# A change to a kernel

A Trainium2 kernel in raw Bass. Each change is traced through the code before it is run; then its result is given, and at the end why.

## The inputs

From the reference program:

~~~python
D_MODEL = 1024
BATCH = 1
SEQ = 256
DEPTH = 2
GRID_W = 64
CTX_LEN = 256
NA_HEADS = 8
NA_HEAD_DIM = 64
NA_WIDTH = NA_HEADS * NA_HEAD_DIM
NA_KR_MAX = 8
NA_KC = 16
SC_WIDTH = D_MODEL - NA_WIDTH
SC_CONV_W = 3
IN_WIDTH = 3 * NA_WIDTH + 3 * SC_WIDTH
CONF_CONV_W = 31
N_EXPERTS = 16
N_GROUPS = 4
EXPERTS_PER_GROUP = N_EXPERTS // N_GROUPS
TOP_K = 2
EXPERT_FF = 512
N_EVEN = (DEPTH + 1) // 2
N_ODD = DEPTH // 2
EPS = 1e-6
kernel_name = "hybrid_natten_shortconv_conformer_grouped_moe_dit"
SPLITS = [NA_WIDTH, 2 * NA_WIDTH, 3 * NA_WIDTH, 3 * NA_WIDTH + SC_WIDTH, 3 * NA_WIDTH + 2 * SC_WIDTH]
_drawn_inputs = setup_inputs
def setup_inputs(seed: int = 0) -> dict:
    key = jax.random.key(seed)
    ks = iter(jax.random.split(key, 32))
    nrm = lambda shape, s: jax.random.normal(next(ks), shape, jnp.float32) * s
    d = D_MODEL
    return {
        "x": nrm((BATCH, SEQ, d), 1.0),
        "c": nrm((BATCH, d), 1.0),
        "ctx": nrm((BATCH, CTX_LEN, d), 1.0),
        "c_ctx": nrm((d,), 1.0),
        "norm1_g": 1.0 + nrm((DEPTH, d), 0.02),
        "norm2_g": 1.0 + nrm((DEPTH, d), 0.02),
        "w_mod": nrm((DEPTH, d, 6 * d), 0.5 * d ** -0.5),
        "b_mod": nrm((DEPTH, 6 * d), 0.02),
        "na_w_in": nrm((N_EVEN, d, IN_WIDTH), d ** -0.5),
        "na_rpb": nrm((N_EVEN, NA_HEADS, 2 * NA_KR_MAX - 1, 2 * NA_KC - 1), 0.02),
        "sc_conv_w": nrm((N_EVEN, SC_CONV_W, SC_WIDTH), SC_CONV_W ** -0.5),
        "ab_w_out": nrm((N_EVEN, d, d), d ** -0.5),
        "cf_pw1_w": nrm((N_ODD, d, 2 * d), d ** -0.5),
        "cf_pw1_b": nrm((N_ODD, 2 * d), 0.02),
        "cf_dw_w": nrm((N_ODD, CONF_CONV_W, d), CONF_CONV_W ** -0.5),
        "cf_dw_b": nrm((N_ODD, d), 0.02),
        "cf_ln_g": 1.0 + nrm((N_ODD, d), 0.02),
        "cf_ln_b": nrm((N_ODD, d), 0.02),
        "cf_pw2_w": nrm((N_ODD, d, d), d ** -0.5),
        "cf_pw2_b": nrm((N_ODD, d), 0.02),
        "router_w": nrm((d, N_EXPERTS), d ** -0.5),
        "router_b": nrm((N_EXPERTS,), 0.01),
        "moe_w1": nrm((DEPTH, N_EXPERTS, d, EXPERT_FF), d ** -0.5),
        "moe_w3": nrm((DEPTH, N_EXPERTS, d, EXPERT_FF), d ** -0.5),
        "moe_w2": nrm((DEPTH, N_EXPERTS, EXPERT_FF, d), EXPERT_FF ** -0.5),
        "final_g": 1.0 + nrm((d,), 0.02),
    }
def setup_inputs(seed=0):
    import zlib
    import numpy as np
    out = dict(_drawn_inputs(seed))
    spreads = {}
    factors = {'na_rpb': 64.0,
     'cf_pw1_b': 5.407,
     'cf_ln_g': 16.992,
     'cf_ln_b': 7.218,
     'cf_pw2_b': 13.894,
     'final_g': 8.093}
    for name, (base, spread) in spreads.items():
        noise = np.random.default_rng([zlib.crc32(name.encode()), seed]).standard_normal(out[name].shape)
        drawn = base * np.exp(spread * noise) if base else spread * noise
        out[name] = __import__('jax').numpy.asarray(drawn.astype(out[name].dtype))
    for name, factor in factors.items():
        out[name] = (out[name] * factor).astype(out[name].dtype)
    return out
~~~

## The kernel

This version passes the check below. Parts that the changes do not touch are left out, as marked.

~~~python
from contextlib import ExitStack
import concourse.bass as bass
from concourse import mybir
F32 = mybir.dt.float32
F32R = mybir.dt.float32r
I32 = mybir.dt.int32
ALU = mybir.AluOpType
ACT = mybir.ActivationFunctionType
AX = mybir.AxisListType
P = 128
D = 1024
KC = D // P
SEQ = 256
CTX = 256
NT = SEQ // P
HALF = 512
GRID_W = 64
ROWS = SEQ // GRID_W
HEADS = 8
DH = 64
NA = HEADS * DH
# ... lines 22 to 24 left out
TAPS = 31
# ... lines 26 to 28 left out
PER_GROUP = EXPERTS // GROUPS
FF = 512
FC = FF // P
TILES = GROUPS + 1
EPS = 1e-6
UNIT = 1024
RAW = 8
SPL = 6
BLOCK = 256
# ... lines 38 to 41 left out
MODS = 12
C_ID, C_TRI, C_ROW, C_SLOT, C_MASK, C_PRIO = 0, P, 2 * P, 2 * P + TILES * P, 2 * P + TILES * P + TILES, 0
C_PRIO = C_MASK + GRID_W
C_FLIP = C_PRIO + GROUPS
# ... lines 46 to 53 stand in the diff
    out = []
    for e in range(PER_GROUP):
        out += [(e, "w1"), (e, "w3")]
        if e:
            out.append((e - 1, "w2"))
    return out + [(PER_GROUP - 1, "w2")]
def first_stream():
    out = []
    def mod(v):
        out.extend(("mod", v, k) for k in range(KC))
# ... lines 64 to 70 stand in the diff
            w(name, c0, width)
# ... lines 72 to 84 stand in the diff
    del out[-2 * 3 - 2:]
# ... lines 86 to 98 left out
FIRST = first_stream()
# ... lines 100 to 105 left out
SECOND_W = W_FIRST + GROUPS * W_GROUP
# ... lines 107 to 114 left out
PER = {
# ... lines 116 to 134 left out
    def __init__(self, L, g, sems, spill=None, spill_raw=None):
        self.L, self.g, self.sems, self.spill, self.spill_raw = L, g, sems, spill, spill_raw
    def wait(self, eng, name, k):
        per, base = (f(self.L) for f in PER[name])
# ... lines 139 to 144 left out
    def sem(self, name):
        return (self.sems if self.spill is None else self.spill)[name]
# ... lines 147 to 149 left out
            eng.wait_ge(self.sems["raw_in"][u % RAW], self.g * (16 * TURN_UNITS[self.L] // RAW) + 16 * (u // RAW + 1))
# ... lines 151 to 154 left out
        return (self.sems["raw_in"] if self.spill is None else self.spill_raw)[u % RAW]
    def stream(self):
        return TURN[self.L] if self.spill is None else TURN[1]
def program(nc, x, c, ctx, c_ctx, norm1_g, norm2_g, w_mod, b_mod, na_w_in, na_rpb, sc_conv_w, ab_w_out,
            cf_pw1_w, cf_pw1_b, cf_dw_w, cf_dw_b, cf_ln_g, cf_ln_b, cf_pw2_w, cf_pw2_b, router_w, router_b,
            moe_w1, moe_w3, moe_w2, final_g, consts, bias_scratch, out):
    with ExitStack() as stack:
        def sb(name, shape, dt=F32):
            return stack.enter_context(nc.sbuf_tensor(name, shape, dt))
        def sem(name):
            return stack.enter_context(nc.semaphore(name))
        raw = sb("raw", [P, RAW, UNIT])
        whi = sb("whi", [P, SPL, UNIT], F32R)
        wlo = sb("wlo", [P, SPL, UNIT], F32R)
        xres = sb("xres", [P, NT, D])
        mods_at = nc.sbuf_base
        mods = sb("mods", [P, 6 * D])
        g2keep = sb("g2keep", [P, D])
        acc = sb("acc", [P, 2, UNIT])
        gB = sb("gB", [P, D])
        cst = sb("cst", [P, C_N])
        ones = sb("ones", [P, P])
        zero = sb("zero", [P, 1])
        cols = sb("cols", [P, R_N])
        dwT = sb("dwT", [P, KC, TAPS])
        rw = sb("rw", [P, KC, EXPERTS])
        rb = sb("rb", [P, EXPERTS])
        stat = sb("stat", [P, 3, 4])
# ... lines 183 to 187 left out
        def at(name, shape, kb, dt=F32, base=None):
            n = 4
            for s in shape[1:]:
                n *= s
            where = (arena if base is None else base) + int(kb * 1024)
            assert base is not None or int(kb * 1024) + n <= room, (name, kb, room)
            return nc.alloc_sbuf_tensor_at(name, shape, dt, offset=where)
        hThi = at("hThi", [P, 2, KC, SEQ], 0, F32R)
        hTlo = at("hTlo", [P, 2, KC, SEQ], 16, F32R)
# ... lines 197 to 207 stand in the diff
        qT = at("qT", [P, 4, SEQ], 48)
# ... lines 209 to 212 left out
        catLo = at("catLo", [P, KC, SEQ], 0, F32R, base=mods_at)
# ... lines 214 to 253 left out
        ytmp2 = at("ytmp2", [P, 2, BLOCK], 8)
# ... lines 255 to 260 stand in the diff
        pw2b_in = sem("pw2b_in")
        raw_in = [sem(f"raw_in{i}") for i in range(RAW)]
        w_rounded = sem("w_rounded")
        unit_done = sem("unit_done")
        w_used = sem("w_used")
        gb_in = sem("gb_in")
        g_folded = sem("g_folded")
        acc_clear = sem("acc_clear")
        acc_in = [sem("acc_in0"), sem("acc_in1")]
        mod_spread = sem("mod_spread")
        mod_copied = sem("mod_copied")
        mod_diag_set = sem("mod_diag_set")
# ... lines 273 to 281 stand in the diff
        h_set = sem("h_set")
        h_T = sem("h_T")
        hT_rounded = sem("hT_rounded")
        hT_rest = sem("hT_rest")
# ... lines 286 to 364 left out
        def _(eng):
# ... lines 366 to 368 left out
            def load_dense(stream, u0):
                for i, unit in enumerate(stream):
                    u = u0 + i
                    free(u)
                    if unit[0] == "mod":
                        _, v, k = unit
                        layer, v = divmod(v, 6)
                        eng.dma_start(raw[:, u % RAW, :], w_mod[layer, k * P:(k + 1) * P, v * D:(v + 1) * D]) \
                           .then_inc(raw_in[u % RAW], 16)
                    else:
                        _, name, c0, h = unit
                        eng.dma_start(dense(raw, u), w_dram[name][:, 4 * h:4 * h + 4, c0:c0 + BLOCK]) \
                           .then_inc(raw_in[u % RAW], 16)
            order = expert_order()
            def load_turn(tn, group):
                for pos, (kind, j) in enumerate(tn.stream()):
# ... lines 385 to 389 left out
                    src = table[tn.L, bass.ds(group * PER_GROUP + e, 1)]
                    if name == "w2":
                        src = src[0, q * P:(q + 1) * P, :]
                        dst = raw[:, slot, :]
                    else:
                        src = src[0].rearrange("(k p) n -> p k n", p=P)[:, 2 * q:2 * q + 2, :]
                        dst = raw[:, slot, :].rearrange("p (k n) -> p k n", k=2)
                    eng.dma_start(dst, src).then_inc(tn.loaded_sem(pos), 16)
# ... lines 398 to 400 left out
            def load_spill(L):
# ... lines 402 to 404 left out
                with eng.If(over > 0):
                    tn = spill_turn(L)
                    load_turn(tn, group)
                    tn.wait(eng, "unit_done", W_GROUP)
# ... lines 409 to 418 stand in the diff
            load_experts(1)
# ... lines 420 to 425 left out
        def _(eng):
            nc.gpsimd.memset(ones[:], 1.0).then_inc(ones_set, 1)
            nc.gpsimd.memset(zero[:], 0.0).then_inc(zero_set, 1)
            nc.gpsimd.memset(rpbt[:], 0.0).then_inc(rpb_set, 1)
            def clear(b, slot, width, src, spread_before):
# ... lines 431 to 445 stand in the diff
            eng.wait_ge(rpb_in, 16 * HEADS)
            eng.dma_start(bias_scratch, rpbt[:]).then_inc(rpb_out, 16)
# ... lines 448 to 457 stand in the diff
                    tile_done(eng, 11)
                if h >= 2:
                    eng.wait_ge(scores, 2 * (h - 1))
                for t in range(NT):
                    for half in range(2):
                        r = 2 * t + half
                        src = bass.AP(tensor=bias_scratch.tensor, offset=(h * 7 + 3 - r) * P,
                                      ap=[[1, GRID_W], [P, ROWS], [1, GRID_W]])
                        dst = bias[half * GRID_W:(half + 1) * GRID_W, h % 2, t, :].rearrange("p (r c) -> p r c", r=ROWS)
                        eng.dma_start(dst, src).then_inc(bias_in[h % 2], 16)
                eng.wait_ge(bias_in[h % 2], 64 * (h // 2 + 1))
                full = bias[:, h % 2].rearrange("p t (r c) -> p (t r) c", r=ROWS)
                mask = cst[:, C_MASK:C_MASK + GRID_W].unsqueeze(1).broadcast_to([P, NT * ROWS, GRID_W])
                nc.gpsimd.tensor_tensor(full, full, mask, ALU.add).then_inc(bias_masked, 1)
# ... lines 472 to 474 left out
                    clear_later(8)
# ... lines 476 to 489 stand in the diff
            def round_dense(u, n):
                eng.wait_ge(raw_in[u % RAW], 16 * (u // RAW + 1))
                if n >= SPL:
                    eng.wait_ge(w_used, n - SPL + 1)
                A.copy(whi[:, n % SPL, :], raw[:, u % RAW, :]).then_inc(w_rounded, 1)
            def round_turn(tn, pos, j):
                tn.loaded(eng, pos)
                tn.wait(eng, "w_used", j - SPL + 1)
# ... lines 498 to 504 stand in the diff
                A.copy(mcols[:, (b - 6) * KC:(b - 5) * KC], ps[:, 6 + b % 2, 0:KC]).then_inc(mod_copied, 1)
            def norm(n, srcs, dsts):
                for i, (s, d) in enumerate(zip(srcs, dsts)):
                    A.activation(d, s, ACT.Square, accum_out=stat[:, 0, i:i + 1]).then_inc(squares, 1)
                eng.wait_ge(meansq, n)
                A.activation(stat[:, 2, 0:len(srcs)], stat[:, 1, 0:len(srcs)], ACT.Sqrt).then_inc(root, 1)
            units = [(u, unit) for u, unit in enumerate(FIRST)]
            dense_units = [u for u, unit in units if unit[0] == "w"]
            pending = iter(list(enumerate(dense_units)))
            def round_upto(k):
                for n, u in pending_list[:]:
                    if n < k:
# ... lines 517 to 555 stand in the diff
                A.copy(kT[:, n, :], ps[:, n % 4, :]).then_inc(proj_taken, 1)
                if n % 2 == 1:
                    round_upto(6 + n + 1)
            for n in range(8):
                blk, tile = n // 4, n % 4
                tile_done(eng, 4 + n)
                A.copy(vv[:, tile, blk * BLOCK:(blk + 1) * BLOCK], ps[:, n % 4, 0:BLOCK]).then_inc(proj_taken, 1)
# ... lines 563 to 583 left out
            for n in range(16 + 1):
# ... lines 585 to 598 left out
                if n >= 1:
# ... lines 600 to 603 left out
                    A.copy(probT[:, m % 2], ps[:, m % 2, :].rearrange("p (k n) -> p k n", k=4)).then_inc(probT_set, 1)
                    if m % 4 == 3:
                        hp = m // 4
                        eng.wait_ge(attended, m + 1)
                        A.copy(catHi[:, hp, :], ps[:, 2 + hp % 2, 0:SEQ]).then_inc(a_rounded, 1)
            round_upto(len(dense_units))
            copy_cols(8)
            copy_cols(9)
            def experts(L):
# ... lines 613 to 619 stand in the diff
                        n = 8 + 8 * L + 2 * t + a
                        eng.wait_ge(h_T, n + 1)
                        A.copy(hTr[:, 4 * a:4 * a + 4, t * P:(t + 1) * P],
                               ps[:, 2 * t + a, :].rearrange("p (k n) -> p k n", k=4)).then_inc(hT_rounded, 1)
                eng.wait_ge(route_pe, 5 * L + 1)
                A.activation(scoT[:], ps[0:EXPERTS, BX, P:P + SEQ], ACT.Sigmoid).then_inc(route_act, 1)
# ... lines 626 to 628 left out
                for a in range(2):
                    A.copy(xghi[:, 4 * a:4 * a + 4, :], ps[:, a, :].rearrange("p (k n) -> p k n", k=4)).then_inc(xg_rounded, 1)
                eng.wait_ge(route_pe, 5 * L + 4)
                A.copy(posB[:], ps[:, BT, 0:SEQ]).then_inc(route_act, 1)
# ... lines 633 to 722 left out
            for ch in range(KC):
                if ch % 2 == 0:
                    eng.wait_ge(centred, 3 + ch // 2)
                A.activation(sT[:, ch, :], cT[:, ch, :], ACT.Silu, bias=cols[:, R_LNB + ch:R_LNB + ch + 1],
                             scale=cols[:, R_LNG + ch:R_LNG + ch + 1]).then_inc(s_act, 1)
                eng.wait_ge(s_act, ch + 1)
                A.copy(sThi[:, ch, :], sT[:, ch, :]).then_inc(s_rounded, 1)
# ... lines 730 to 734 left out
        def _(eng):
            V = nc.vector
            own = [0]
            def link(ins):
                own[0] += 1
                ins.then_inc(vec, 1)
                eng.wait_ge(vec, own[0])
# ... lines 742 to 758 stand in the diff
                    u, unit = todo.pop(0)
                    if unit[0] == "w":
# ... lines 761 to 767 stand in the diff
                        u, unit = todo.pop(0)
                        if unit[0] == "w":
# ... lines 770 to 776 stand in the diff
            def inv_root(n, count):
                eng.wait_ge(root, n)
                link(V.reciprocal(stat[:, 0, 0:count], stat[:, 2, 0:count]))
            def fold_gain(scale, n):
                eng.wait_ge(gb_in, 16 * n)
                V.scalar_tensor_tensor(out=scale, in0=scale, scalar=1.0, in1=gB[:], op0=ALU.add, op1=ALU.mult).then_inc(g_folded, 1)
                eng.wait_ge(g_folded, n)
# ... lines 784 to 815 stand in the diff
                if n % 2 == 0:
                    upto(20 + n)
                tile_done(eng, 20 + n)
                eng.wait_ge(proj_taken, 16 + n + 1)
                V.tensor_tensor(ghp[:, n, 1:SEQ + 1], ps[:, n % 4, 0:SEQ], gcT[:, n, :], ALU.mult).then_inc(proj_vec, 1)
            for n in range(4):
# ... lines 822 to 824 left out
                for tap in range(3):
                    w = cols[:, R_CONV + 4 * tap + n:R_CONV + 4 * tap + n + 1]
                    src = ghp[:, n, tap:tap + SEQ]
# ... lines 828 to 858 left out
            def mix(n, base, gate, tmp, extra=None):
                blk, t = n // 2, n % 2
                cols_ = slice(blk * BLOCK, (blk + 1) * BLOCK)
                tile_done(eng, base + n)
                src = ps[:, n % 4, 0:BLOCK]
                if extra is not None:
                    link(V.tensor_tensor(tmp[:, n % 2, :], src, extra[:, cols_], ALU.add))
                    src = tmp[:, n % 2, :]
                link(V.tensor_tensor(tmp[:, n % 2, :], src, gate[:, cols_], ALU.mult))
                V.tensor_tensor(xres[:, t, cols_], xres[:, t, cols_], tmp[:, n % 2, :], ALU.add).then_inc(x_mixed, 1)
            g1 = mods[:, 2 * D:3 * D]
            for n in range(8):
                if n == 2:
                    upto(32)
                mix(n, PROJ["out"], g1, ytmp)
# ... lines 874 to 880 stand in the diff
                inv_root([2, 5][L], 2)
                eng.wait_ge(x_mixed, 8 * (L + 1))
                for t in range(NT):
                    modulated(htok[:, t, :], xres[:, t, :], t, mods[:, 4 * D:5 * D], mods[:, 3 * D:4 * D])
                if L == 0:
                    units(8)
# ... lines 887 to 973 left out
                                    ALU.subtract).then_inc(tn.sem("unit_done"), 1)
# ... lines 975 to 1048 left out
                with eng.If(over > 0):
                    tn = spill_turn(L)
                    set_spread(cst[:, C_SLOT + GROUPS:C_SLOT + GROUPS + 1]).then_inc(spread_set, 1)
# ... lines 1052 to 1061 left out
                V.memset(stat[:, 1, :], 0.0).then_inc(layer_out, 1)
            experts(0)
# ... lines 1064 to 1070 stand in the diff
            def rest_second(k):
                while second and second[0][1] - SECOND_W < k:
                    u, n = second.pop(0)
                    rest_dense(u, n)
            rest_second(6)
# ... lines 1076 to 1082 stand in the diff
            link(V.memset(uT[:, :, 0:PAD], 0.0))
            link(V.memset(uT[:, :, PAD + SEQ:], 0.0))
            def conv(c0, until):
                first = own[0]
                for i, tap in enumerate(range(PE_TAPS, TAPS)):
                    for m in range(2):
                        ch = c0 + m
                        src, w = uT[:, ch, tap:tap + SEQ], dwT[:, ch, tap:tap + 1]
# ... lines 1091 to 1125 left out
            for q in range(4):
                V.tensor_tensor(cT[:, 2 * q:2 * q + 2, :], cT[:, 2 * q:2 * q + 2, :],
                                mB[:].unsqueeze(1).broadcast_to([P, 2, SEQ]), ALU.mult).then_inc(centred, 1)
            for ch in range(KC):
                eng.wait_ge(s_rounded, ch + 1)
                V.tensor_tensor(sTlo[:, ch, :], sT[:, ch, :], sThi[:, ch, :], ALU.subtract).then_inc(s_rest, 1)
            eng.wait_ge(pw2b_in, 16)
            for n in range(8):
                if n == 2:
                    rest_second(len(SECOND))
                mix(n, PROJ["pw2"], mods[:, 2 * D:3 * D], ytmp2, pbB)
# ... lines 1137 to 1143 stand in the diff
        @block.tensor
        def _(eng):
            T = nc.tensor
            def three(dst, lhi, llo, rhi, rlo, first, last):
                T.matmul(dst, lhi, rhi, start=first, stop=False)
# ... lines 1149 to 1164 stand in the diff
                    ins = T.matmul(ps[:, 6 + b % 2, k:k + 1], acc[:, b % 2, k * P:(k + 1) * P], ones[:, 0:1],
# ... lines 1166 to 1199 stand in the diff
            base_w = [0]
            def have(n):
                u = w_unit[n]
                eng.wait_ge(unit_done, u + 1)
# ... lines 1204 to 1230 left out
            def block_left(acts, width_tok, banks, free):
                n0 = nw[0]
                have(n0 + 1)
                for m in range(2):
                    free(nproj[0])
                    dst = ps[:, banks[nproj[0] % len(banks)], 0:width_tok]
# ... lines 1237 to 1242 stand in the diff
                        if m == 1 and k == 3:
# ... lines 1244 to 1246 left out
            def block_right(acts, tiles, banks, free):
                n0 = nw[0]
                have(n0 + 1)
                for i, t in enumerate(tiles):
# ... lines 1251 to 1257 left out
                            i3.then_inc(w_used, 1)
# ... lines 1259 to 1265 stand in the diff
            for _ in range(2):
                block_left(xc, SEQ + CTX, four, after_copy)
            spread_mod(2)
            for _ in range(2):
                block_right(lambda k, part, t: (hThi, hTlo)[part][:, t // 2, k, (t % 2) * P:(t % 2 + 1) * P],
# ... lines 1271 to 1284 left out
            def score(n):
                h, t = n // 2, n % 2
                lo = (h % 2) * DH
# ... lines 1288 to 1299 left out
            for n in range(16):
# ... lines 1301 to 1314 left out
                hp, lo = h // 2, (h % 2) * DH
# ... lines 1316 to 1322 left out
            def after_mix(base, x0):
                def free(n):
                    if n - base >= 4:
                        eng.wait_ge(x_mixed, x0 + n - base - 3)
# ... lines 1327 to 1331 left out
                    spread_cols(8)
# ... lines 1333 to 1339 stand in the diff
                                              htok[:, t, (4 * a + k) * P:(4 * a + k + 1) * P], ident)
# ... lines 1341 to 1347 stand in the diff
                eng.wait_ge(route_act, 3 * L + 1)
                for t in range(NT):
                    ins = T.transpose(ps[:, BX, t * EXPERTS:(t + 1) * EXPERTS], scoT[:, t * P:(t + 1) * P],
                                      cst[0:EXPERTS, C_ID:C_ID + EXPERTS])
# ... lines 1352 to 1465 left out
                    eng.nop()
# ... lines 1467 to 1478 stand in the diff
            slot_n = [SECOND_W]
# ... lines 1480 to 1539 left out
XBANK = [BX] * 4
# ... lines 1541 to 1547 stand in the diff
    out, tiles, units = [], 0, 0
    for per, blocks in ((2, 2), (4, 2), (2, 2), (2, 2), (2, 2), (2, 2), (2, 4), (2, 8), (2, 4)):
        for _ in range(blocks):
            if units == W_FIRST:
                units = SECOND_W
            units += DENSE
# ... lines 1554 to 1579 left out
def kernel(**inputs):
# ... lines 1581 to 1585 left out
    for name in _INS:
        a = np.ascontiguousarray(inputs[name])
        arrays[f"in_{name}"] = a
        args.append(nc.dram_tensor(f"in_{name}", a.shape, mybir.dt.from_np(a.dtype), kind="ExternalInput").ap())
    arrays["in_consts"] = shape_constants()
    args.append(nc.dram_tensor("in_consts", [P, C_N], F32, kind="ExternalInput").ap())
    args.append(nc.dram_tensor("bias_scratch", [HEADS * 7, P], F32, kind="Internal").ap())
    args.append(nc.dram_tensor("out_0", [1, SEQ, D], F32, kind="ExternalOutput").ap())
# ... lines 1594 to 1596 left out
~~~

## The check

Each version is built for the chip and then run in the instruction-level simulator with its race detector on. The run must end, and the outputs must be finite and agree with the reference within bounds. A version can fail by a data race, a semaphore race, a deadlock, NaN or inf, wrong values, a read of memory that it has not written, or a refusal by the build. The simulator fills memory that was never written with NaN and refuses most reads of bytes that still belong to an earlier tile.

## Change 1, to the kernel above

~~~diff
--- before.py
+++ after.py
@@ -46,8 +46,9 @@
 C_LOW = C_FLIP + P
 C_OFF = C_LOW + PER_GROUP ** 2
 C_N = C_OFF + PER_GROUP ** 2
-R_C, R_CC, R_CONV, R_PW1, R_DWB, R_LNG, R_LNB = 0, 8, 16, 28, 44, 52, 60
-R_N = 68
+R_C, R_CC, R_G, R_B, R_CONV, R_PW1, R_DWB, R_LNG, R_LNB = 0, 8, 16, 24, 40, 52, 68, 76, 84
+R_N = 92
+R_EARLY = R_CONV
 PE_TAPS = 13
 BA, BB, BC, BY, BT, BX = (0, 2), (1, 3), 3, 4, 6, 7
 def expert_order():
@@ -64,7 +65,7 @@
     def w(name, c0, width):
         for c in range(c0, c0 + width, BLOCK):
             out.extend(("w", name, c, h) for h in range(DENSE))
-    def between(name_cols, mods_, per):
+    def between(name_cols, mods_, per, ahead=True):
         m = [("mod", v, k) for v in mods_ for k in range(KC)]
         first = len(out)
         for name, c0, width in name_cols:
@@ -72,13 +73,18 @@
         units = out[first:]
         del out[first:]
         for u in units:
+            if not ahead:
+                out.append(u)
+                if u is units[0]:
+                    continue
             out.extend(m[:per])
             del m[:per]
-            out.append(u)
+            if ahead:
+                out.append(u)
         out.extend(m)
     mod(0)
     mod(1)
-    between([("in", NA, NA), ("in", 2 * NA, NA)], (2, 3), 2)
+    between([("in", NA, NA), ("in", 2 * NA, NA)], (2, 3), 2, ahead=False)
     between([("in", 0, NA), ("in", 3 * NA + SC, SC), ("in", 3 * NA + 2 * SC, SC), ("in", 3 * NA, SC)], (4, 5), 1)
     between([("out", 0, D)], (6, 7, 8), 3)
     late = out[-2 * 3 - 2:]
@@ -197,11 +203,13 @@
         hx = at("hx", [P, NT, D], 32)
         hc = at("hc", [P, NT, D], 40)
         ctxt = at("ctxt", [P, NT, D], 52)
-        cG = at("cG", [P, D], 60)
-        ccB = at("ccB", [P, KC, P], 64)
-        stage = at("stage", [R_N, P], 0)
+        early = at("early", [R_EARLY, P], 0)
+        stage = at("stage", [R_N - R_EARLY, P], 0.5)
+        early_rows = at("early_rows", [2, 2 * D], 20)
+        pair = at("pair", [P, KC, 2], 68)
+        smod = at("smod", [P, 2 * KC, 2], 68.5)
+        xT = (at("xT", [P, KC, SEQ], 60), at("ctxT", [P, KC, SEQ], 0, base=mods_at))
         dwst = at("dwst", [TAPS, D], 1)
-        brow = at("brow", [1, 2 * D], 5)
         rpbt = at("rpbt", [HEADS * 7, P], 13)
         kT = at("kT", [P, 4, SEQ + CTX], 32)
         vv = at("vv", [P, 4, NA], 40)
@@ -255,6 +263,7 @@
         ps = stack.enter_context(nc.psum_tensor("ps", [P, 8, HALF], F32))
         ident = cst[:, C_ID:C_ID + P]
         consts_in = sem("consts_in")
+        early_in = sem("early_in")
         rows_in = sem("rows_in")
         x_in = sem("x_in")
         small_in = sem("small_in")
@@ -273,9 +282,14 @@
         ones_set = sem("ones_set")
         rows_T = sem("rows_T")
         cols_set = sem("cols_set")
-        cc_set = sem("cc_set")
-        ctx_unit = sem("ctx_unit")
-        ctx_mod = sem("ctx_mod")
+        pair_set = sem("pair_set")
+        x_normed = sem("x_normed")
+        xT_set = sem("xT_set")
+        rows_copied = sem("rows_copied")
+        early_cols = sem("early_cols")
+        early_h = sem("early_h")
+        early_rounded = sem("early_rounded")
+        early_rest = sem("early_rest")
         squares = sem("squares")
         meansq = sem("meansq")
         root = sem("root")
@@ -409,10 +423,10 @@
                 with eng.Else():
                     eng.nop()
                 eng.end_ifs()
-            load_dense(FIRST[:RAW], 0)
+            load_dense(FIRST[:4], 0)
             eng.dma_start(ctxt[:], ctx[0].rearrange("(t p) d -> p t d", p=P)).then_inc(x_in, 16)
             eng.dma_start(xres[:], x[0].rearrange("(t p) d -> p t d", p=P)).then_inc(x_in, 16)
-            load_dense(FIRST[RAW:], RAW)
+            load_dense(FIRST[4:], 4)
             load_experts(0)
             load_spill(0)
             load_dense(SECOND, SECOND_U)
@@ -431,15 +445,15 @@
                 if spread_before is not None:
                     eng.wait_ge(mod_spread, spread_before)
                 nc.gpsimd.memset(acc[:, slot, 0:width], 0.0).then_inc(acc_clear, 1)
-                eng.wait_ge(acc_clear, b + 1)
+                eng.wait_ge(acc_clear, b - 1)
                 eng.dma_start(acc[0:1, slot, 0:width], src).then_inc(acc_in[slot], 16)
             def load_g(n, src):
                 if n:
                     eng.wait_ge(g_folded, n)
                 eng.dma_start(gB[:], src.partition_broadcast(P)).then_inc(gb_in, 16)
-            for b in range(2):
-                clear(b, b, D, b_mod[0:1, b * D:(b + 1) * D], None)
-            load_g(0, norm1_g[0])
+            for b in range(2, 4):
+                clear(b, b % 2, D, b_mod[0:1, b * D:(b + 1) * D], None)
+            load_g(0, norm2_g[0])
             eng.wait_ge(rpb_set, 1)
             for h in range(HEADS):
                 eng.dma_start(rpbt[h * 7:(h + 1) * 7, 48:48 + 2 * KCOL - 1], na_rpb[0, h, 4:11, :]).then_inc(rpb_in, 16)
@@ -448,10 +462,8 @@
             def clear_later(b):
                 layer, v = divmod(b, 6)
                 clear(b, b % 2, D, b_mod[layer:layer + 1, v * D:(v + 1) * D], spread_count(b - 2))
-            for b in range(2, 7):
+            for b in range(4, 7):
                 clear_later(b)
-                if b == 2:
-                    load_g(1, norm2_g[0])
             eng.wait_ge(rpb_out, 16)
             for h in range(HEADS):
                 if h == 0:
@@ -476,14 +488,14 @@
             clear_later(9)
             clear_later(10)
             clear_later(11)
-            load_g(2, norm1_g[1])
+            load_g(1, norm1_g[1])
             eng.wait_ge(h_T, 13)
             eng.dma_start(pbB[:], cf_pw2_b[0].partition_broadcast(P)).then_inc(pw2b_in, 16)
-            load_g(3, norm2_g[1])
-            load_g(4, final_g)
+            load_g(2, norm2_g[1])
+            load_g(3, final_g)
             for s in acc_in:
-                eng.wait_ge(s, 16 * (MODS // 2))
-            eng.wait_ge(gb_in, 16 * 5)
+                eng.wait_ge(s, 16 * (MODS // 2 - 1))
+            eng.wait_ge(gb_in, 16 * 4)
         @block.scalar
         def _(eng):
             A = nc.scalar
@@ -498,7 +510,7 @@
                 A.copy(whi[:, (MOE_W[tn.L] + j) % SPL, :], raw[:, (MOE_U[tn.L] + pos) % RAW, :]).then_inc(tn.sem("w_rounded"), 1)
             def copy_mod(b):
                 for i in range(2):
-                    eng.wait_ge(mod_spread, 2 * b + i + 1)
+                    eng.wait_ge(mod_spread, spread_count(b) - 1 + i)
                     A.copy(mods[:, b * D + i * HALF:b * D + (i + 1) * HALF], ps[:, 6 + i, :]).then_inc(mod_copied, 1)
             def copy_cols(b):
                 eng.wait_ge(mod_spread, spread_count(b))
@@ -517,39 +529,47 @@
                         round_dense(u, n)
                         pending_list.remove((n, u))
             pending_list = list(pending)
+            eng.dma_start(early[R_C:R_C + 8, :], c.rearrange("a (k p) -> (a k) p", p=P)).then_inc(early_in, 16)
+            eng.dma_start(early[R_CC:R_CC + 8, :], c_ctx.rearrange("(k p) -> k p", p=P)).then_inc(early_in, 16)
             eng.dma_start(cst[:], consts).then_inc(consts_in, 16)
-            eng.dma_start(stage[R_C:R_C + 8, :], c.rearrange("a (k p) -> (a k) p", p=P)).then_inc(rows_in, 16)
-            eng.dma_start(stage[R_CC:R_CC + 8, :], c_ctx.rearrange("(k p) -> k p", p=P)).then_inc(rows_in, 16)
-            eng.dma_start(brow[0:1, :], b_mod[0:1, 0:2 * D]).then_inc(rows_in, 16)
-            eng.dma_start(stage[R_CONV:R_CONV + 12, :], sc_conv_w[0].rearrange("t (k p) -> (t k) p", p=P)).then_inc(rows_in, 16)
-            eng.dma_start(stage[R_PW1:R_PW1 + 16, :], cf_pw1_b[0].rearrange("(k p) -> k p", p=P)).then_inc(rows_in, 16)
-            eng.dma_start(stage[R_DWB:R_DWB + 8, :], cf_dw_b[0].rearrange("(k p) -> k p", p=P)).then_inc(rows_in, 16)
-            eng.dma_start(stage[R_LNG:R_LNG + 8, :], cf_ln_g[0].rearrange("(k p) -> k p", p=P)).then_inc(rows_in, 16)
-            eng.dma_start(stage[R_LNB:R_LNB + 8, :], cf_ln_b[0].rearrange("(k p) -> k p", p=P)).then_inc(rows_in, 16)
+            eng.dma_start(early[R_G:R_G + 8, :], norm1_g[0].rearrange("(k p) -> k p", p=P)).then_inc(early_in, 16)
+            eng.dma_start(early[R_B:R_B + 16, :], b_mod[0, 0:2 * D].rearrange("(k p) -> k p", p=P)).then_inc(early_in, 16)
+            eng.wait_ge(rows_T, 1)
+            A.activation(pair[:].rearrange("p k s -> p s k"), ps[:, 4, 0:2 * KC].rearrange("p (s k) -> p s k", s=2), ACT.Silu) \
+             .then_inc(pair_set, 1)
+            A.activation(cols[:, 0:16], ps[:, 4, 0:16], ACT.Silu).then_inc(cols_set, 1)
+            A.copy(cols[:, 16:R_EARLY], ps[:, 4, 16:R_EARLY]).then_inc(cols_set, 1)
+            first_row = lambda r: r - R_EARLY
+            for r, n, src in ((R_CONV, 12, sc_conv_w[0].rearrange("t (k p) -> (t k) p", p=P)),
+                              (R_PW1, 16, cf_pw1_b[0].rearrange("(k p) -> k p", p=P)),
+                              (R_DWB, 8, cf_dw_b[0].rearrange("(k p) -> k p", p=P)),
+                              (R_LNG, 8, cf_ln_g[0].rearrange("(k p) -> k p", p=P)),
+                              (R_LNB, 8, cf_ln_b[0].rearrange("(k p) -> k p", p=P))):
+                eng.dma_start(stage[first_row(r):first_row(r) + n, :], src).then_inc(rows_in, 16)
             eng.dma_start(dwst[:], cf_dw_w[0]).then_inc(rows_in, 16)
             eng.dma_start(rw[:], router_w.rearrange("(k p) n -> p k n", p=P)).then_inc(small_in, 16)
             eng.dma_start(rb[:], router_b.partition_broadcast(P)).then_inc(small_in, 16)
-            eng.wait_ge(rows_T, 1)
-            A.activation(cols[:, 0:16], ps[:, 6, 0:16], ACT.Silu).then_inc(cols_set, 1)
-            A.copy(cols[:, 16:R_N], ps[:, 6, 16:R_N]).then_inc(cols_set, 1)
-            eng.wait_ge(rows_T, 2)
-            A.copy(dwT[:].rearrange("p k t -> p (k t)"), ps[:, 7, 0:KC * TAPS]).then_inc(cols_set, 1)
-            eng.wait_ge(cols_set, 3)
-            eng.wait_ge(ones_set, 1)
-            for k in range(KC):
-                A.activation(ccB[:, k, :], ones[:], ACT.Copy, scale=cols[:, R_CC + k:R_CC + k + 1]).then_inc(cc_set, 1)
             eng.wait_ge(x_in, 32)
             norm(1, [xres[:, 0], xres[:, 1], ctxt[:, 0], ctxt[:, 1]], [hx[:, 0], hx[:, 1], hc[:, 0], hc[:, 1]])
-            copy_mod(0)
-            copy_mod(1)
-            round_upto(4)
+            eng.wait_ge(unit_done, KC)
+            A.copy(early_rows[:, 0:D].rearrange("p (a n) -> p a n", a=2), ps[0:2, 0:2, :]).then_inc(rows_copied, 1)
+            for n in range(8):
+                i, t, a = n // 4, n // 2 % 2, n % 2
+                eng.wait_ge(h_T, n + 1)
+                A.copy(xT[i][:, 4 * a:4 * a + 4, t * P:(t + 1) * P], ps[:, 4 + n % 4, :].rearrange("p (k n) -> p k n", k=4)) \
+                 .then_inc(xT_set, 1)
+            eng.wait_ge(unit_done, 2 * KC)
+            A.copy(early_rows[:, D:2 * D].rearrange("p (a n) -> p a n", a=2), ps[0:2, 2:4, :]).then_inc(rows_copied, 1)
+            round_upto(2)
             eng.wait_ge(rpb_out, 16)
-            for i in range(4):
-                for a in range(2):
-                    n = 2 * i + a
-                    eng.wait_ge(h_T, n + 1)
-                    A.copy(hThi[:, i // 2, 4 * a:4 * a + 4, (i % 2) * P:(i % 2 + 1) * P],
-                           ps[:, n, :].rearrange("p (k n) -> p k n", k=4)).then_inc(hT_rounded, 1)
+            eng.wait_ge(rows_T, 3)
+            A.copy(cols[:, R_EARLY:R_N], ps[:, 4, 0:R_N - R_EARLY]).then_inc(cols_set, 1)
+            A.copy(dwT[:].rearrange("p k t -> p (k t)"), ps[:, 5, 0:KC * TAPS]).then_inc(cols_set, 1)
+            for k in range(KC):
+                for i in range(2):
+                    eng.wait_ge(early_h, 2 * k + i + 1)
+                    A.copy(hThi[:, i, k, :], xT[i][:, k, :]).then_inc(early_rounded, 1)
+            eng.wait_ge(cols_set, 4)
             round_upto(6)
             for n in range(4):
                 tile_done(eng, n)
@@ -613,7 +633,7 @@
                 eng.wait_ge(x_mixed, (L + 1) * 8)
                 norm(2 + 2 * L, [xres[:, 0], xres[:, 1]], [htok[:, 0], htok[:, 1]])
                 if L == 0:
-                    eng.wait_ge(mod_copied, 12)
+                    eng.wait_ge(mod_copied, spread_count(5))
                 A.copy(g2keep[:], mods[:, 5 * D:6 * D]).then_inc(g2_kept, 1)
                 for t in range(NT):
                     for a in range(2):
@@ -742,17 +762,15 @@
             def rest_dense(u, n):
                 eng.wait_ge(w_rounded, n + 1)
                 V.tensor_tensor(wlo[:, n % SPL, :], raw[:, u % RAW, :], whi[:, n % SPL, :], ALU.subtract).then_inc(unit_done, 1)
-            def sum_mod(u, b, k, ctx_too):
+            def sum_mod(u, b, k):
                 eng.wait_ge(raw_in[u % RAW], 16 * (u // RAW + 1))
                 if k == 0:
-                    eng.wait_ge(acc_in[b % 2], 16 * (b // 2 + 1))
+                    eng.wait_ge(acc_in[b % 2], 16 * (b // 2))
                 else:
                     eng.wait_ge(unit_done, FIRST.index(("mod", b, k - 1)) + 1)
-                if ctx_too:
-                    eng.wait_ge(ctx_unit, u + 1)
                 V.scalar_tensor_tensor(out=acc[:, b % 2, :], in0=raw[:, u % RAW, :], scalar=cols[:, R_C + k:R_C + k + 1],
                                        in1=acc[:, b % 2, :], op0=ALU.mult, op1=ALU.add).then_inc(unit_done, 1)
-            todo = [(u, unit) for u, unit in enumerate(FIRST)]
+            todo = [(u, unit) for u, unit in enumerate(FIRST)][2 * KC:]
             nw = [0]
             def upto(k):
                 while nw[0] < k:
@@ -761,7 +779,7 @@
                         rest_dense(u, nw[0])
                         nw[0] += 1
                     else:
-                        sum_mod(u, unit[1], unit[2], unit[1] < 2)
+                        sum_mod(u, unit[1], unit[2])
             def units(count):
                 for _ in range(count):
                     if todo:
@@ -770,7 +788,7 @@
                             rest_dense(u, nw[0])
                             nw[0] += 1
                         else:
-                            sum_mod(u, unit[1], unit[2], False)
+                            sum_mod(u, unit[1], unit[2])
             def mean_eps(n, count):
                 eng.wait_ge(squares, n)
                 V.tensor_scalar(stat[:, 1, 0:count], stat[:, 0, 0:count], 1.0 / D, EPS, ALU.mult, ALU.add).then_inc(meansq, 1)
@@ -784,32 +802,33 @@
             def modulated(dst, src, i, gain, shift):
                 link(V.scalar_tensor_tensor(out=dst, in0=src, scalar=stat[:, 0, i:i + 1], in1=gain, op0=ALU.mult, op1=ALU.mult))
                 V.tensor_tensor(dst, dst, shift, ALU.add).then_inc(h_set, 1)
+            mean_eps(4, 4)
+            inv_root(1, 4)
+            for i, (src, dst, t) in enumerate(((xres, hx, 0), (xres, hx, 1), (ctxt, hc, 0), (ctxt, hc, 1))):
+                V.tensor_scalar(dst[:, t, :], src[:, t, :], stat[:, 0, i:i + 1], None, ALU.mult).then_inc(x_normed, 1)
+            eng.wait_ge(unit_done, 2 * KC)
+            upto(2)
             eng.wait_ge(cols_set, 2)
-            mean_eps(4, 4)
-            while todo[0][1][1] in (0, 1):
-                u, unit = todo.pop(0)
-                sum_mod(u, unit[1], unit[2], True)
-            inv_root(1, 4)
-            eng.wait_ge(ctx_mod, 2)
-            eng.wait_ge(gb_in, 16)
-            link(V.scalar_tensor_tensor(out=cG[:].rearrange("p (a n) -> p a n", a=2), in0=ps[:, 2:4, :], scalar=1.0,
-                                        in1=gB[:].rearrange("p (a n) -> p a n", a=2), op0=ALU.add, op1=ALU.mult))
-            for t in range(NT):
-                modulated(hc[:, t, :].rearrange("p (a n) -> p a n", a=2), ctxt[:, t, :].rearrange("p (a n) -> p a n", a=2),
-                          2 + t, cG[:].rearrange("p (a n) -> p a n", a=2), ps[:, 0:2, :])
-            eng.wait_ge(mod_copied, 4)
-            fold_gain(mods[:, D:2 * D], 1)
-            for t in range(NT):
-                modulated(hx[:, t, :], xres[:, t, :], t, mods[:, D:2 * D], mods[:, 0:D])
-            upto(2)
-            for i in range(4):
-                for a in range(2):
-                    n = 2 * i + a
-                    eng.wait_ge(hT_rounded, n + 1)
-                    hi = hThi[:, i // 2, 4 * a:4 * a + 4, (i % 2) * P:(i % 2 + 1) * P]
-                    lo = hTlo[:, i // 2, 4 * a:4 * a + 4, (i % 2) * P:(i % 2 + 1) * P]
-                    V.tensor_tensor(lo, ps[:, n, :].rearrange("p (k n) -> p k n", k=4), hi, ALU.subtract).then_inc(hT_rest, 1)
+            eng.wait_ge(early_cols, 2)
+            two = [P, 2 * KC, 2]
+            link(V.tensor_tensor(smod[:], ps[:, 0, 0:4 * KC].rearrange("p (k s) -> p k s", s=2),
+                                 cols[:, R_B:R_B + 2 * KC].unsqueeze(2).broadcast_to(two), ALU.add))
+            link(V.scalar_tensor_tensor(out=smod[:, KC:2 * KC, :], in0=smod[:, KC:2 * KC, :], scalar=1.0,
+                                        in1=cols[:, R_G:R_G + KC].unsqueeze(2).broadcast_to([P, KC, 2]), op0=ALU.add, op1=ALU.mult))
+            eng.wait_ge(xT_set, 8)
+            def early_remainder(k):
+                for i in range(2):
+                    eng.wait_ge(early_rounded, 2 * k + i + 1)
+                    V.tensor_tensor(hTlo[:, i, k, :], xT[i][:, k, :], hThi[:, i, k, :], ALU.subtract).then_inc(early_rest, 1)
+            for k in range(KC):
+                for i in range(2):
+                    V.tensor_scalar(xT[i][:, k, :], xT[i][:, k, :], smod[:, KC + k, i:i + 1], smod[:, k, i:i + 1],
+                                    ALU.mult, ALU.add).then_inc(early_h, 1)
+                if k:
+                    early_remainder(k - 1)
+            early_remainder(KC - 1)
             upto(16)
+            eng.wait_ge(cols_set, 4)
             link(V.memset(ghp[:, :, 0:1], 0.0))
             link(V.memset(ghp[:, :, SEQ + 1:SEQ + 2], 0.0))
             for n in range(4):
@@ -874,7 +893,7 @@
                 if n >= 2:
                     units(2)
             def experts(L):
-                fold_gain(mods[:, 4 * D:5 * D], [2, 4][L])
+                fold_gain(mods[:, 4 * D:5 * D], [1, 3][L])
                 if L == 0:
                     units(3)
                 mean_eps([6, 10][L], 2)
@@ -1064,7 +1083,7 @@
             mean_eps(8, 2)
             inv_root(3, 2)
             eng.wait_ge(mod_copied, SPREADS + 4 * GROUPS)
-            fold_gain(mods[:, D:2 * D], 3)
+            fold_gain(mods[:, D:2 * D], 2)
             for t in range(NT):
                 modulated(fh[:, t, :], xres[:, t, :], t, mods[:, D:2 * D], mods[:, 0:D])
             second = [(SECOND_U + i, SECOND_W + i) for i in range(len(SECOND))]
@@ -1076,7 +1095,7 @@
             for t in range(NT):
                 for a in range(2):
                     n = 12 + 2 * t + a
-                    eng.wait_ge(hT_rounded, n + 1)
+                    eng.wait_ge(hT_rounded, n - 8 + 1)
                     hi = fThi[:, 4 * a:4 * a + 4, t * P:(t + 1) * P]
                     lo = fTlo[:, 4 * a:4 * a + 4, t * P:(t + 1) * P]
                     V.tensor_tensor(lo, ps[:, 2 * t + a, :].rearrange("p (k n) -> p k n", k=4), hi, ALU.subtract).then_inc(hT_rest, 1)
@@ -1137,7 +1156,7 @@
             experts(1)
             mean_eps(12, 2)
             inv_root(6, 2)
-            eng.wait_ge(gb_in, 16 * 5)
+            eng.wait_ge(gb_in, 16 * 4)
             for t in range(NT):
                 V.scalar_tensor_tensor(out=fh[:, t, :], in0=xres[:, t, :], scalar=stat[:, 0, t:t + 1], in1=gB[:],
                                        op0=ALU.mult, op1=ALU.mult).then_inc(out_set, 1)
@@ -1149,16 +1168,16 @@
                 T.matmul(dst, llo, rhi, start=False, stop=False)
                 return T.matmul(dst, lhi, rlo, start=False, stop=last)
             def spread_mod(b):
-                if b == 0:
-                    eng.wait_ge(cols_set, 3)
+                if b == 2:
+                    eng.wait_ge(cols_set, 4)
                 else:
-                    eng.wait_ge(mod_copied, 2 * b)
+                    eng.wait_ge(mod_copied, spread_count(b - 1))
                 last_u = max(u for u, unit in enumerate(FIRST) if unit[0] == "mod" and unit[1] == b)
                 eng.wait_ge(unit_done, last_u + 1)
                 for i in range(2):
                     T.matmul(ps[:, 6 + i, :], ones[:], acc[:, b % 2, i * HALF:(i + 1) * HALF], start=True, stop=True).then_inc(mod_spread, 1)
             def spread_cols(b):
-                eng.wait_ge(mod_copied, 12 if b < 8 else spread_count(b - 2))
+                eng.wait_ge(mod_copied, spread_count(max(b - 2, 5)))
                 last_u = max(u for u, unit in enumerate(FIRST) if unit[0] == "mod" and unit[1] == b)
                 eng.wait_ge(unit_done, last_u + 1)
                 for k in range(KC):
@@ -1166,34 +1185,41 @@
                                    start=True, stop=True)
                 ins.then_inc(mod_spread, 1)
             eng.wait_ge(consts_in, 16)
-            eng.wait_ge(rows_in, 16 * 9)
-            T.transpose(ps[:, 6, 0:R_N], stage[:], cst[0:R_N, C_ID:C_ID + R_N]).then_inc(rows_T, 1)
+            eng.wait_ge(early_in, 16 * 4)
+            T.transpose(ps[:, 4, 0:R_EARLY], early[:], cst[0:R_EARLY, C_ID:C_ID + R_EARLY]).then_inc(rows_T, 1)
+            eng.wait_ge(pair_set, 1)
+            sources = [(hx, 0), (hx, 1), (hc, 0), (hc, 1)]
+            for u in range(2 * KC):
+                b, k = u // KC, u % KC
+                eng.wait_ge(raw_in[u % RAW], 16 * (u // RAW + 1))
+                for i in range(2):
+                    ins = T.matmul(ps[0:2, 2 * b + i, :], pair[:, k, :], raw[:, u % RAW, i * HALF:(i + 1) * HALF],
+                                   start=(k == 0), stop=(k == KC - 1))
+                ins.then_inc(unit_done, 1)
+                n = u - KC
+                if n >= 0:
+                    (src, t), a = sources[n // 2], n % 2
+                    if n == 0:
+                        eng.wait_ge(cols_set, 2)
+                    if n >= 4:
+                        eng.wait_ge(xT_set, n - 3)
+                    if a == 0:
+                        eng.wait_ge(x_normed, n // 2 + 1)
+                    for k in range(4):
+                        ins = T.transpose(ps[:, 4 + n % 4, k * P:(k + 1) * P], src[:, t, (4 * a + k) * P:(4 * a + k + 1) * P], ident)
+                    ins.then_inc(h_T, 1)
+            for b in range(2):
+                eng.wait_ge(rows_copied, b + 1)
+                for k in range(KC):
+                    n = KC * b + k
+                    ins = T.transpose(ps[:, 0, 2 * n:2 * n + 2], early_rows[:, n * P:(n + 1) * P], cst[0:2, C_ID:C_ID + 2])
+                ins.then_inc(early_cols, 1)
+            eng.wait_ge(rows_in, 16 * 6)
+            eng.wait_ge(xT_set, 8)
+            T.transpose(ps[:, 4, 0:R_N - R_EARLY], stage[:], cst[0:R_N - R_EARLY, C_ID:C_ID + R_N - R_EARLY]).then_inc(rows_T, 1)
             for k in range(KC):
-                ins = T.transpose(ps[:, 7, k * TAPS:(k + 1) * TAPS], dwst[:, k * P:(k + 1) * P], cst[0:TAPS, C_ID:C_ID + TAPS])
+                ins = T.transpose(ps[:, 5, k * TAPS:(k + 1) * TAPS], dwst[:, k * P:(k + 1) * P], cst[0:TAPS, C_ID:C_ID + TAPS])
             ins.then_inc(rows_T, 1)
-            eng.wait_ge(cc_set, KC)
-            for b in range(2):
-                for k in range(KC):
-                    u = KC * b + k
-                    eng.wait_ge(raw_in[u % RAW], 16 * (u // RAW + 1))
-                    for i in range(2):
-                        cols_ = slice(b * D + i * HALF, b * D + (i + 1) * HALF)
-                        ins = T.matmul(ps[:, 2 * b + i, :], ccB[:, k, :], raw[:, u % RAW, i * HALF:(i + 1) * HALF],
-                                       start=(k == 0), stop=False)
-                    ins.then_inc(ctx_unit, 1)
-                for i in range(2):
-                    ins = T.matmul(ps[:, 2 * b + i, :], ones[0:1, :], brow[0:1, b * D + i * HALF:b * D + (i + 1) * HALF],
-                                   start=False, stop=True)
-                ins.then_inc(ctx_mod, 1)
-                spread_mod(b)
-            order = [(hx, 0), (hx, 1), (hc, 0), (hc, 1)]
-            eng.wait_ge(h_set, 4)
-            eng.wait_ge(mod_copied, 4)
-            for i, (src, t) in enumerate(order):
-                for a in range(2):
-                    for k in range(4):
-                        ins = T.transpose(ps[:, 2 * i + a, k * P:(k + 1) * P], src[:, t, (4 * a + k) * P:(4 * a + k + 1) * P], ident)
-                    ins.then_inc(h_T, 1)
             nw = [0]
             nproj = [0]
             w_unit = [u for u, unit in enumerate(FIRST) if unit[0] == "w"] + [SECOND_U + i for i in range(len(SECOND))]
@@ -1237,6 +1263,8 @@
                     if width_tok > HALF // 2:
                         dst = dst.rearrange("p (a n) -> p a n", a=2)
                     for k in range(KC):
+                        if nproj[0] == 0:
+                            eng.wait_ge(early_rest, 2 * (k + 1))
                         T.matmul(dst, wpart(n0, k, 0, m * P, P), acts(k, 0), start=(k == 0), stop=False)
                         i2 = T.matmul(dst, wpart(n0, k, 1, m * P, P), acts(k, 0), start=False, stop=False)
                         i3 = T.matmul(dst, wpart(n0, k, 0, m * P, P), acts(k, 1), start=False, stop=(k == KC - 1))
@@ -1259,7 +1287,6 @@
                     finish(i3, i == len(tiles) - 1)
                 nw[0] += DENSE
             four = [0, 1, 2, 3]
-            eng.wait_ge(hT_rest, 8)
             def after_copy(n):
                 if n >= 4:
                     eng.wait_ge(proj_taken, n - 3)
@@ -1333,7 +1360,7 @@
             spread_cols(9)
             def experts(L):
                 for t in range(NT):
-                    eng.wait_ge(h_set, 4 + 4 * L + t + 1)
+                    eng.wait_ge(h_set, 4 * L + t + 1)
                     for a in range(2):
                         for k in range(4):
                             ins = T.transpose(ps[:, 2 * t + a, k * P:(k + 1) * P],
@@ -1341,7 +1368,7 @@
                         ins.then_inc(h_T, 1)
                 eng.wait_ge(small_in, 32)
                 eng.wait_ge(mod_copied, spread_count(9))
-                eng.wait_ge(hT_rounded, 8 + 8 * L + 4)
+                eng.wait_ge(hT_rounded, 8 * L + 4)
                 for k in range(KC):
                     ins = T.matmul(ps[0:EXPERTS, BX, P:P + SEQ], rw[:, k, :], hTr[:, k, :], start=(k == 0), stop=(k == KC - 1))
                 ins.then_inc(route_pe, 1)
@@ -1467,12 +1494,12 @@
                 eng.end_ifs()
             experts(0)
             for t in range(NT):
-                eng.wait_ge(h_set, 6 + t + 1)
+                eng.wait_ge(h_set, 2 + t + 1)
                 for a in range(2):
                     for k in range(4):
                         ins = T.transpose(ps[:, 2 * t + a, k * P:(k + 1) * P], fh[:, t, (4 * a + k) * P:(4 * a + k + 1) * P], ident)
                     ins.then_inc(h_T, 1)
-            eng.wait_ge(hT_rest, 12)
+            eng.wait_ge(hT_rest, 4)
             nproj[0] = PROJ["pw1"]
             w_off = SECOND_W - W_FIRST
             nw[0] = W_FIRST
@@ -1541,7 +1568,7 @@
 MOD_PE = [24, 28, 40, 44]
 MOD_DVE = [20, 36]
 def spread_count(b):
-    return 2 * (b + 1) if b < 6 else 12 + b - 5
+    return 2 * (b - 1) if b < 6 else 8 + b - 5
 SPREADS = spread_count(MODS - 1)
 PROJ = {"out": 28, "pw1": 36, "pw2": 36 + 16}
 def tile_ends():
~~~

### Trace

1. Hunks in order.
- Column map: rows R_G and R_B are added, R_N = 92, R_EARLY = 40.
- `between` gains `ahead=False` for mods 2 and 3.
- Arena: `early`, `stage`, `early_rows`, `pair`, `smod`, `xT` replace `cG`, `ccB`, `brow`.
- Semaphores are swapped. The sync queue loads 4 units before ctxt and xres.
- Pool: `acc` clears start at b=2, and gB loads are renumbered.
- ACT: two-stage columns, `xT` copies, per-k rounding.
- DVE: mods 0 and 1 are dropped, and modulation is done in the transposed layout.
- PE: a 2-row matmul for mods 0 and 1 into banks 0-3, transposes into banks 4-7, `early_cols` into bank 0.
- The h_set, hT_rounded, hT_rest, gb_in, mod_copied and spread_count constants are renumbered.

2. Rows. `early` gets 8+8+8+16 = 40 rows from four DMAs, and `early_in` is awaited at 64. `stage` gets 12+16+8+8+8 = 52 = R_N-R_EARLY rows. With dwst that is six DMAs, against `rows_in` 16*6. `rows_T` reaches 1 (early), 2 (stage), 3 (dwst), and ACT awaits 1 and 3. Every transposed row is written.

3. Addresses. `early` is 0-0.5 KB, `stage` 0.5-1, `dwst` 1-5, `rpbt` 13-13.5, all under hThi (0-16). `early_rows` is 20-28, under hTlo. `xT[0]` is 60-68, `pair` 68 KB plus 64 B, `smod` 68.5 KB plus 128 B. `ctxT` covers the first 8 KB of `mods`, which is columns 0 to 2D. Is that part still written? Only by mods 0 and 1, whose `copy_mod` calls are gone; b=2 begins at 2D. The first hThi write follows ACT's waits on rpb_out and rows_T 3. The first hTlo write follows early_cols 2. The printed named buffers take 138088 B, but the allocations of lines 183-187 are left out, so the room total cannot be formed.

4. Unit order. DENSE is 2 (slices 4h:4h+4 of 8). Units 0-15 are mods 0 and 1. Then w0=16, w1=17, mods 18 and 19, w2=20, mods, w3=23, w4=26, w5=29, w6=32, w7=35, mods 36-39. Mod 2 ends at u=28, mod 3 at u=39. `upto(2)` takes only 16 and 17, so no `sum_mod` runs before the `cols_set` wait.

5. unit_done. PE posts 1-16. ACT awaits 8 and 16, and DVE awaits 16 before its first own increment. Can two engines satisfy one of those waits? No: `eng.wait_ge(unit_done, 2 * KC)` on DVE separates them.

6. First PE loop. u=0..7 write banks 0 and 1 of partitions 0-1 from `pair[:, k, :]` [128,2] and raw fp32 [128,512]; this is legal. u=8 writes banks 2 and 3, then n=0 awaits cols_set 2 before bank 4, which ACT was reading. n=4 (u=12) awaits xT_set 1 for bank 4; n=7 awaits 4. ACT reaches those copies after unit_done 8, which does not depend on x_normed. The x_normed chain is squares 4, meansq 1, root 1, so no cycle forms. The inner `k` shadows the outer one after its last use.

7. Values. n=0..7 maps to hx0, hx0, hx1, hx1, hc0, hc0, hc1, hc1, and ACT's i=n//4, t=n//2%2, a=n%2 agree. `early_rows` columns 128n land in bank 0 columns 2n, 2n+1, with s=0 for c and 1 for c_ctx. `smod` 0-7 is the shift. 8-15 is (scale+bias+1)*g, computed after `link`. The modulation uses `smod[:, KC + k, i]` and `smod[:, k, i]`, which is the same formula as before.

8. Handoff per k. DVE posts early_h 2k+i+1, ACT copies and posts early_rounded, DVE subtracts and posts early_rest. k=0: PE awaits 2; k=4: 10; k=7: 16. Could PE's first write of bank 0 meet DVE's read for smod? early_rest 2 comes after the linked read, so it is ordered. Banks 1-3 were released by rows_copied 2. PE reads the strided `[:, :, k, :]` while DVE and ACT write k+1; those bytes are disjoint.

9. Banks 4-7. Stage and dwst transposes follow xT_set 8. ACT reads banks 4 and 5 and posts cols_set 3 and 4. `spread_mod(2)` awaits 4 before banks 6 and 7, whose ACT reads were covered by xT_set 8.

10. acc. `clear(2)` awaits acc_clear 1, `clear(3)` awaits 2. `sum_mod` awaits acc_in 16*(b//2): 16 for b=2 and 3, 48 for b=6. Each slot ends at 80 = 16*5. `clear_later(4)` awaits spread_count(2)=2. `copy_mod(2)` awaits 1 and 2, b=5 awaits 7 and 8. b=6 posts the 9th, b=11 the 14th. mod_copied gives 8+6 = 14 = SPREADS.

11. Later-mod deadlock. `spread_mod(2)` now needs unit_done 29, which includes w4. ACT's `round_upto(6)` rounds w4 without any w_used, before its first tile copy. Loading u=29 needs unit_done 22, which DVE reaches from `upto(16)`. After tile 3 ACT rounds w9 (u=43), which needs about unit_done 36 and w_used 4; both are reachable. No cycle shows. The bodies of `free` and the placement of `copy_mod` are left out.

12. Renumbered counts. h_set: L0 1-2, fh 3-4, L1 5-6. h_T keeps its first 8. hT_rounded: 4, then 5-8, then 12. hT_rest: 4. g_folded runs 1, 2, 3 and gb_in ends at 64. All agree.

13. Removed waits. ACT's `ones_set` wait went with `ccB`, and no printed line now awaits it. PE still reads `ones` in `spread_mod(2)`. Is that read ordered? Pool issues memset ones, zero, rpbt, then the acc memset, and awaits acc_clear. The acc DMA posts acc_in, DVE waits on it and posts unit_done, and PE waits on that. Does completion of the acc memset cover ones? The Trainium skill's GPSIMD page says core k starts instruction N+1 as it finishes its share of N, and that an instruction completes only when all eight cores are done. Each core has therefore finished ones before acc_clear rises. The no-barrier warning concerns a following Pool instruction that reads another core's partitions without a wait, which differs from this chain. The order rests on in-order completion rather than on ones' own semaphore, so the detector's view is the residual doubt.

14. catLo reuses ctxT after early_rest 16. Left-out overlays at 60-68 have printed first-write candidates (ghp memset, after `upto(16)`) that follow early_rounded 16.

15. Weighing. No certain fault follows from the printed lines. The riskiest new access is PE's read of `ones`, closed by `eng.wait_ge(acc_clear, b - 1)` and the acc_in to unit_done chain. After it come hidden mod_copied constants and arena room. The forecast is that the version passes, with a data race as the leading alternative.

Verdict before the run: it passes the check (chance of passing: 75 in 100).

### Result

The version passed the check.

## Why change 1 passed

A near version failed with a data race:

~~~text
RaceCondition: Single-core race (core 0)
WRITE(hTlo_50) without proper synchronization with prior op READ(smod_58) which is DVE instruction #29, but this WRITE is only synchronized with DVE instructions through #26.
Prior Instruction I-3184 : DVE TensorScalarPtr out=[dt.float32@xT_59_set+1280:[[2048, 128], [1, 256]]] in=[dt.float32@xT_59_set+1280:[[2048, 128], [1, 256]], dt.float32@smod_58_set+26:[[32, 128], [1, 1]], dt.float32@smod_58_set+10:[[32, 128], [1, 1]]] op0=AluOpType.mult reverse0=False op1=AluOpType.add reverse1=False apply_transpose=False is_tensor_scalar_addr=False is_scalar_tensor_tensor=False is_tensor_tensor_scan=False negate_second_output=False  update:S[early_h]++1
[cut]
~~~

From that version to this one:

~~~diff
--- before.py
+++ after.py
@@ -207,6 +207,6 @@
         stage = at("stage", [R_N - R_EARLY, P], 0.5)
         early_rows = at("early_rows", [2, 2 * D], 20)
-        pair = at("pair", [P, KC, 2], 28)
-        smod = at("smod", [P, 2 * KC, 2], 28.5)
+        pair = at("pair", [P, KC, 2], 68)
+        smod = at("smod", [P, 2 * KC, 2], 68.5)
         xT = (at("xT", [P, KC, SEQ], 60), at("ctxT", [P, KC, SEQ], 0, base=mods_at))
         dwst = at("dwst", [TAPS, D], 1)
~~~

The easiest place to break is `smod`, which must survive the whole per-`k` loop while `hTlo` is already being filled. `hTlo` takes 16 KiB from offset 16, so each `hTlo[:, i, k, :]` is 1 KiB. `smod` is 128 B.

In the near version `smod` sat at 28.5, inside `hTlo[:, 1, 4, :]` (28 to 29). The message's prior read has `xT` +1280 and `smod` +26 and +10: that is k=5, i=0, which posts early_h 11. The write is then likely `early_remainder(4)` with i=1. It waits for early_rounded 10, which follows early_h 10 and so only the k=4, i=1 modulation. Counting the interleaving puts that one at DVE #26 and the read at #29, as the message says. Issue order on DVE did not count as an order there.

Beyond the race, by the code, that write would replace the coefficients that k=6 and k=7 still need (not run on its own).

This version keeps it right with `smod = at("smod", [P, 2 * KC, 2], 68.5)`: past `xT[0]` (60 to 68) and outside `hThi` and `hTlo`. `pair` ends at 68 KiB plus 64 B, below it. The deciding rule comes from the message: a write needs a synchronized order with a prior read of the same bytes by a compute instruction, on one engine too.

The trace in hindsight. The forecast was right. One answer in step 3 is false as worded: the first 8 KB of `mods` is not written only by mods 0 and 1, since `catLo` sits on it and `fold_gain(mods[:, D:2 * D], 2)` writes columns D to 2D for the second layer. Both come after the last use of `ctxT`, so the verdict is not touched; step 14 names `catLo` itself. Step 3 decided most of it by placing `smod` at 68.5 KB, and step 8 followed early_h, early_rounded and early_rest. Neither step asked whether `smod` outlives the first `hTlo` writes, which is the risk the near version shows.

Recounted and correct: 138088 B, mod 2 ending at unit 28, slots ending at 80, and 14 for `SPREADS`. Steps 3, 11 and 14 leaned on left-out lines (arena room, `free`, the placement of `copy_mod`, overlays at 60 to 68). The build settles that the room suffices, and the run settles for the simulator that no deadlock occurs and that the `ones` read of step 13 is not flagged; the run settles nothing about the chip.

To carry over. When a small table is placed in an arena under a larger buffer, and a loop interleaves filling that buffer with reads of the table, find the slice that covers the table and check that its write waits for the table's last read, on the same engine too.
